# A change to a kernel

A Trainium2 kernel in raw Bass. Each change is traced through the code before it is run; then its result is given, and at the end why.

## The inputs

From the reference program:

~~~python
D_MODEL = 1024
BATCH = 1
SEQ = 1024
DEPTH = 1
MIX_W = D_MODEL
M_HEADS = 4
M_HEAD_DIM = MIX_W // (2 * M_HEADS)
M_W = M_HEADS * M_HEAD_DIM
M_CHUNK = 128
CONV_K = 5
N_GATE = 4 * M_HEADS
A_HEADS = 4
A_V_DIM = (MIX_W - M_W) // A_HEADS
A_NOPE = A_V_DIM
A_ROPE = A_NOPE // 2
A_W = A_HEADS * A_V_DIM
Q_LORA = 3 * D_MODEL // 8
KV_LORA = D_MODEL // 4
ROPE_BASE = 10000.0
Q_BLOCK = 128
N_GROUPS = 4
EXP_PER_GROUP = 8
N_EXPERTS = N_GROUPS * EXP_PER_GROUP
TOP_K = 2
D_EXPERT = D_MODEL // 2
MOE_BLOCK = 128
POS_OFFSET_MAX = 1024
LN_EPS = 1e-5
RMS_EPS = 1e-6
IN_SIZES = (M_W, M_W, M_W, M_W, N_GATE, Q_LORA, KV_LORA, A_ROPE)
N_IN = 4 * M_W + N_GATE + Q_LORA + KV_LORA + A_ROPE
kernel_name = 'hymba_mlstm_mla_hmoe_deepnorm_encoder'
_drawn_inputs = setup_inputs
def setup_inputs(seed: int = 0) -> dict:
    key = jax.random.key(seed)
    ks = iter(jax.random.split(key, 48))
    f32 = jnp.float32
    L, D = DEPTH, D_MODEL
    beta = (8.0 * DEPTH) ** -0.25
    def nrm(shape, scale):
        return scale * jax.random.normal(next(ks), shape, f32)
    x = nrm((BATCH, SEQ, D), 1.0)
    c = nrm((BATCH, D), 1.0)
    positions = (jnp.arange(SEQ, dtype=jnp.int32)[None, :]
                 + jax.random.randint(next(ks), (BATCH, 1), 0, POS_OFFSET_MAX, dtype=jnp.int32))
    fb = jnp.linspace(3.0, 6.0, M_HEADS, dtype=f32)
    zb = jnp.zeros((M_HEADS,), f32)
    gate_base = jnp.stack([zb, fb, zb, fb])
    return {
        'x': x,
        'c': c,
        'positions': positions,
        'w_ada': nrm((L, D, 6 * D), 0.5 * D ** -0.5),
        'b_ada': nrm((L, 6 * D), 0.02),
        'w_in': nrm((L, D, N_IN), D ** -0.5),
        'conv_w': nrm((L, CONV_K, 2 * M_W), CONV_K ** -0.5),
        'conv_b': nrm((L, 2 * M_W), 0.02),
        'gate_b': gate_base[None] + nrm((L, 4, M_HEADS), 0.1),
        'mh_norm_g': 1.0 + nrm((L, M_W), 0.02),
        'q_norm_g': 1.0 + nrm((L, Q_LORA), 0.02),
        'kv_norm_g': 1.0 + nrm((L, KV_LORA), 0.02),
        'w_uq': nrm((L, Q_LORA, A_HEADS * (A_NOPE + A_ROPE)), Q_LORA ** -0.5),
        'w_ukv': nrm((L, KV_LORA, A_HEADS * (A_NOPE + A_V_DIM)), KV_LORA ** -0.5),
        'attn_norm_g': 1.0 + nrm((L, A_W), 0.02),
        'w_out': nrm((L, MIX_W, D), beta * MIX_W ** -0.5),
        'ln1_g': 1.0 + nrm((L, D), 0.02),
        'ln1_b': nrm((L, D), 0.02),
        'w_rg': nrm((L, D, N_GROUPS), D ** -0.5),
        'b_rg': nrm((L, N_GROUPS), 0.01),
        'w_re': nrm((L, D, N_EXPERTS), D ** -0.5),
        'b_re': nrm((L, N_EXPERTS), 0.01),
        'w_gate': nrm((L, N_EXPERTS, D, D_EXPERT), D ** -0.5),
        'w_up': nrm((L, N_EXPERTS, D, D_EXPERT), D ** -0.5),
        'w_down': nrm((L, N_EXPERTS, D_EXPERT, D), beta * D_EXPERT ** -0.5),
        'ln2_g': 1.0 + nrm((L, D), 0.02),
        'ln2_b': nrm((L, D), 0.02),
    }
def setup_inputs(seed=0):
    import zlib
    import numpy as np
    out = dict(_drawn_inputs(seed))
    spreads = {}
    factors = {'conv_b': 8.0,
     'mh_norm_g': 22.0,
     'q_norm_g': 8.0,
     'kv_norm_g': 4.097,
     'attn_norm_g': 14.253,
     'b_rg': 8.0,
     'b_re': 5.828,
     'ln2_g': 7.73,
     'ln2_b': 7.83}
    for name, (base, spread) in spreads.items():
        noise = np.random.default_rng([zlib.crc32(name.encode()), seed]).standard_normal(out[name].shape)
        drawn = base * np.exp(spread * noise) if base else spread * noise
        out[name] = jnp.asarray(drawn.astype(out[name].dtype))
    for name, factor in factors.items():
        out[name] = (out[name] * factor).astype(out[name].dtype)
    return out
~~~

## The kernel

This version passes the check below. Parts that the changes do not touch are left out, as marked.

~~~python
from contextlib import ExitStack, contextmanager
import numpy as np
import concourse.bass as bass
from concourse import mybir
F32 = mybir.dt.float32
I32 = mybir.dt.int32
ALU = mybir.AluOpType
ACT = mybir.ActivationFunctionType
AX = mybir.AxisListType.X
P = 128
D = 1024
T = 1024
TT = T // P
KD = D // P
# ... lines 15 to 19 left out
FE = 512
KF = FE // P
# ... lines 22 to 25 left out
ASCALE = (HD + RO) ** -0.5
BIG = 1e30
EARLY = 2 * D // 512
GATED = 4
LATE = 4 * D // 512 - GATED
OOB = 4096
LC = 32
LB = NB * P
# ... lines 34 to 39 stand in the diff
C_IM99 = C_SEL + H * P
C_INV = C_IM99 + 32
C_IOTA = C_INV + 32
C_PCOL = C_IOTA + P
C_END = C_PCOL + 1
def constants():
# ... lines 46 to 52 left out
    c[:, C_ONE:C_ONE + P] = 1
# ... lines 54 to 56 left out
    c[::32, C_SUM:C_SUM + P] = 1
# ... lines 58 to 66 left out
        self.eng, self.sem, self.n, self.off = eng, sem, 0, 0
# ... lines 68 to 87 left out
class Kernel:
    def __init__(self, nc, ins, out):
        self.nc, self.i, self.out = nc, ins, out
        self.ctx = ExitStack()
        self.live = []
        self.scratch_dram()
    def sb(self, name, shape, dt=F32, ctx=None):
        return (ctx or self.ctx).enter_context(self.nc.sbuf_tensor(name, shape, dt))
    def sem(self, name):
        self.live.append(self.nc.alloc_semaphore(name=name))
        return self.live[-1]
# ... lines 99 to 102 left out
    def scratch_dram(self):
        d = lambda n, s, dt=F32: self.nc.dram_tensor(n, s, dt, kind="Internal").ap()
        self.u2d = d("u2_rows", (T, D))
        self.x1d = d("x1_rows", (T, D))
        self.ybuf = d("expert_rows", (2 * T, D))
        self.md = d("m_rows_by_head", (2, H, T))
        self.ad, self.bd = d("a_rows_by_head", (2 * H * T,)), d("log_f_sums", (2 * TT * H,))
    def build(self):
        nc = self.nc
        with self.ctx:
            self.ps = self.ctx.enter_context(nc.psum_tensor("ps", [P, 8, 512], F32))
            self.cst = self.sb("cst", [P, C_END])
# ... lines 115 to 120 stand in the diff
                self.tab = self.sb("sin_cos", [P, 2, TT, 32], ctx=mix)
                self.lat_g = self.sb("lat_g", [P, QL // P + KVL // P], ctx=mix)
# ... lines 123 to 125 left out
                by_tile = lambda at, n: self.lat_in[:, TT * at:TT * (at + n)].rearrange("p (t n) -> p t n", t=TT)
                self.cq, self.ckv, self.kr = by_tile(0, QL), by_tile(QL, KVL), by_tile(QL + KVL, RO)
                self.gt = self.sb("gates", [P, TT, 16], ctx=mix)
                self.uT = self.sb("uT", [P, KD, T], ctx=mix)
# ... lines 130 to 136 stand in the diff
                        self.project_tokens()
                    self.qkT = self.sb("qkT", [P, 8, T], ctx=up)
                    self.project_channels(up)
                    self.mlstm(up)
# ... lines 141 to 148 left out
            self.g2, self.b2 = self.sb("ln2_g", [P, D]), self.sb("ln2_b", [P, D])
            self.experts()
    def c(self, at, n=P, parts=P):
        return self.cst[0:parts, at:at + n]
    def project_tokens(self):
        nc, ps, cst, mod = self.nc, self.ps, self.cst, self.mod
# ... lines 155 to 165 left out
        w_ada = self.i["w_ada"].rearrange("(p k) n -> p k n", k=KD)
# ... lines 167 to 170 left out
        ca, wt = self.ca, self.wt
        cols = [(0, 512), (512, 512), (1024, 400), (1424, 320)]
        with ExitStack() as x, nc.Block() as block:
            cc = self.sb("c_cols", [P, KD], ctx=x)
            brow = self.sb("b_ada_rows", [32, P], ctx=x)
            part = mod[:, 4, :].rearrange("p (j n) -> p j n", j=2)
            modc = self.sb("mod_cols", [P, 2, KD], ctx=x)
            xs = self.sb("x_tiles", [P, 2, D], ctx=x)
            xn = self.sb("x_normed_tiles", [P, 2, D], ctx=x)
# ... lines 180 to 184 left out
            SH, SC = 0, 1
            @block.sync
            def _(sp):
                sp.dma_start(cc[:], self.i["c"].rearrange("(p k) -> p k", k=KD)).then_inc(s_c, 16)
                sp.dma_start(xs[:, 0], x_t[0]).then_inc(s_x[0], 16)
                for n in range(EARLY):
                    sp.dma_start(w[n], w_ada[:, :, n * 512:n * 512 + 512]).then_inc(s_w[n], 16)
# ... lines 192 to 205 left out
            def _(dve):
# ... lines 207 to 221 left out
                def modulated(t):
                    dve.wait_ge(s_tr, t + 1)
                    for k in range(4, KD):
                        op = nc.vector.tensor_scalar(self.uT[:, k, t * P:(t + 1) * P], ps[:, 1, (k - 4) * P:(k - 3) * P],
                                                     modc[:, SC, k:k + 1], modc[:, SH, k:k + 1], ALU.mult, ALU.add)
                    op.then_inc(s_ud, 1)
# ... lines 228 to 251 left out
            def _(act):
                with nc.allow_non_contiguous_dma("one column of ones"):
                    act.dma_start(cst[:, C_ID:C_ID + P], self.i["consts"][:, C_ID:C_ID + P]).then_inc(s_const, 16)
                    act.dma_start(cst[:, C_SUM:C_SUM + 1], self.i["consts"][:, C_SUM:C_SUM + 1]).then_inc(s_const, 16)
                act.dma_start(brow[:], self.i["b_ada"][0:32 * P].rearrange("(a n) -> a n", n=P)).then_inc(s_brow, 16)
                act.wait_ge(s_c, 16)
                nc.scalar.activation(ca[:], cc[:], ACT.Silu).then_inc(s_cact, 1)
                def partial(n):
# ... lines 260 to 262 left out
                    nc.scalar.copy(part[:, n % 2], ps[:, 2 + n % 2, :]).then_inc(s_part, 1)
# ... lines 264 to 266 left out
                def modulated(t):
                    act.wait_ge(s_tr, t + 1)
                    for k in range(4):
                        op = nc.scalar.activation(self.uT[:, k, t * P:(t + 1) * P], ps[:, 0, k * P:(k + 1) * P], ACT.Identity,
                                                  bias=modc[:, SH, k:k + 1], scale=modc[:, SC, k:k + 1])
                    op.then_inc(s_ua, 1)
# ... lines 273 to 275 left out
                def latents(t):
                    act.wait_ge(s_g[3], t + 1)
                    nc.scalar.copy(self.ckv[:, t, :], ps[:, 5, 0:256])
                    nc.scalar.copy(self.kr[:, t, :], ps[:, 5, 256:320]).then_inc(s_e[3], 1)
# ... lines 280 to 351 left out
    def project_channels(self, up):
        nc, ps = self.nc, self.ps
# ... lines 354 to 379 left out
        w_ada = self.i["w_ada"].rearrange("(p k) n -> p k n", k=KD)
        with ExitStack() as x, nc.Block() as block:
# ... lines 382 to 394 left out
            rows = self.sb("a_rows", [H, 2, T], ctx=x)
# ... lines 396 to 411 left out
            def _(sp):
# ... lines 413 to 431 left out
                sp.dma_start(rows[:], self.ad.rearrange("(d h x) -> h d x", d=2, h=H)).then_inc(s_rows, 16)
# ... lines 433 to 439 left out
                sp.dma_start(self.md.rearrange("d h t -> h d t"), rows[:]).then_inc(s_mst, 16)
# ... lines 441 to 444 left out
                for d in range(2):
                    at = d * (TT - 1) * P
                    sp.dma_start(self.mb0[:, d], self.md[d][:, at:at + P].partition_broadcast(P)).then_inc(self.s_mb[d][0], 16)
                sp.dma_start(self.w_late0, w_ada[:, :, EARLY * 512:EARLY * 512 + PC]).then_inc(self.s_lw[0], 16)
            @block.gpsimd
            def _(pool):
                nc.gpsimd.memset(step[:], 0.0).then_inc(s_zero, 1)
                pool.wait_ge(s_mg, 16)
                nc.gpsimd.tensor_tensor(self.hm[:], self.hm[:], mg.unsqueeze(1).to_broadcast([P, TT, H * HD]), ALU.mult).then_inc(s_gm, 1)
                pool.wait_ge(s_gm, 1)
            @block.tensor
            def _(pe):
                m_ = nc.tensor
# ... lines 458 to 478 left out
                m_.transpose(ps[0:64, 5, 0:P], ahc[:].rearrange("p d h c -> p (d h c)"), self.c(C_ID)).then_inc(s_at, 1)
# ... lines 480 to 482 left out
                m_.transpose(ps[:, 6, 0:64], mT[:], self.cst[0:64, C_ID:C_ID + 64]).then_inc(s_mc, 1)
# ... lines 484 to 490 left out
            def _(act):
# ... lines 492 to 497 left out
                a.activation(flat(nf[:]), flat(nf[:]), ACT.Ln, bias=1.0).then_inc(s_l, 1)
# ... lines 499 to 503 left out
                for c in range(7):
# ... lines 505 to 508 left out
                    a.copy(raw[:, j, 2:T + 2], ps[:, 2 * j:2 * j + 2, :].rearrange("p a b -> p (a b)")).then_inc(s_raw[j], 1)
# ... lines 510 to 513 left out
                a.copy(raw[:, 1, 2:T // 2 + 2], ps[:, 2, :]).then_inc(s_lraw, 1)
# ... lines 515 to 520 left out
                a.copy(raw[:, 1, T // 2 + 2:T + 2], ps[:, 3, :]).then_inc(s_lraw, 1)
# ... lines 522 to 525 left out
            def _(dve):
# ... lines 527 to 581 left out
                def convolved_last():
                    dve.wait_ge(s_act[1], 3)
                    for n, (t0, t1) in enumerate(SPLIT):
                        dve.wait_ge(s_lraw, n + 1)
                        part = acc[:, 1, t0:t1]
# ... lines 587 to 603 left out
                def maxima():
                    dve.wait_ge(s_rows, 48)
                    st = step[:].rearrange("h d c t -> h d (c t)")
                    v.tensor_tensor_scan(rows[:, 0, :], st[:, 0, :], rows[:, 0, :], 0.0, ALU.add, ALU.max).then_inc(s_M, 1)
                    v.tensor_tensor_scan(rows[:, 1, :][:, ::-1], st[:, 1, :][:, ::-1], rows[:, 1, :][:, ::-1], 0.0, ALU.add, ALU.max).then_inc(s_M, 1)
# ... lines 609 to 638 left out
    def mlstm(self, up):
        nc, ps = self.nc, self.ps
        N = ("mm", "w", "a", "sc", "kt", "p", "kw", "q", "o", "cm", "h", "cn")
        S = {n: [self.sem(f"ml_{n}{d}") for d in range(2)] for n in N}
# ... lines 643 to 649 stand in the diff
        self.s_gg, self.s_wkv = [self.sem(f"lat_g_loaded{j}") for j in range(2)], self.sem("w_ukv_loaded")
        self.wkv = self.mod[:, 0:2, :]
        with ExitStack() as x, nc.Block() as block:
# ... lines 653 to 655 left out
            cst8 = sb("Caug", [P, 2, H, HD + 1])
            den = sb("den", [P, 2, H])
# ... lines 658 to 664 stand in the diff
            cols = lambda i, d: slice(chunk(i, d) * P, (chunk(i, d) + 1) * P)
            @block.sync
            def _(sp):
                def modulation(n):
                    if n > 1:
                        sp.wait_ge(s_lp, n - 1)
                    at = EARLY * 512 + n * PC
                    sp.dma_start(w_late[n % 2], w_ada[:, :, at:at + PC]).then_inc(s_lw[n % 2], 16)
# ... lines 673 to 677 left out
                def bias(r):
                    at = EARLY * 512 + r * D
                    sp.dma_start(late_rows[r], self.i["b_ada"][at:at + D].partition_broadcast(P)).then_inc(s_lb[r], 16)
                maxima(*HALVES[2])
                maxima(*HALVES[3])
                bias(0)
                modulation(1)
# ... lines 685 to 699 stand in the diff
                a = nc.scalar
                def decays(i, d):
# ... lines 702 to 705 left out
                    for h in range(H):
                        op = a.activation(ab[:, d, h, :], mb[i % 2][:, d, h, :], ACT.Exp, bias=self.mext[:, d, c + 1, h:h + 1], scale=-1.0)
                    op.then_inc(S["a"][d], 1)
                    act.wait_ge(S["mm"][d], i + 1)
                    for h in range(H):
                        op = a.activation(w[:, d, h, :], w[:, d, h, :], ACT.Exp, bias=self.acol[:, d, c, h:h + 1], scale=-1.0)
# ... lines 712 to 724 left out
                keys(0, 1)
                decays(1, 0)
# ... lines 727 to 736 stand in the diff
            def _(pe):
                t = nc.tensor
# ... lines 739 to 781 left out
                def partial(n):
# ... lines 783 to 785 left out
                    for k in range(KD):
                        j = 32 * (k % 4)
                        m = t.matmul(ps[j:j + 32, 7, 0:PC], self.ca[:, k:k + 1].to_broadcast([P, 32]), w_late[n % 2][:, k, :], start=k < 4, stop=k >= 4)
                    m.then_inc(s_lp, 1)
                def spread(n):
                    pe.wait_ge(s_lpc, n + 1)
                    t.matmul(ps[:, 7, PC:2 * PC], self.c(C_SUM), part[:], start=True, stop=True).then_inc(s_ls, 1)
                scores(0, 0)
                key_turns(0, 0)
                scores(0, 1)
                partial(0)
                key_turns(0, 1)
# ... lines 798 to 810 stand in the diff
                ch = Chain(dve, s_v)
                po = ps[:, 3:5, 0:2 * hn].rearrange("p b (h e) -> p b h e", h=2)
                def masked(i, d):
# ... lines 814 to 816 left out
                    v.tensor_tensor(w[:, d], mb[i % 2][:, d], self.c((C_MFW, C_MBW)[d]).unsqueeze(1).to_broadcast([P, H, P]), ALU.add).then_inc(S["mm"][d], 1)
# ... lines 818 to 827 left out
                def rows(i, d):
# ... lines 829 to 835 left out
                    v.tensor_tensor(self.hdir[:, d, c:c + 1, :].rearrange("p a (b h e) -> p (a b) h e", b=2, h=2),
                                    po[:, :, :, 0:HD], den4.to_broadcast([P, 2, 2, HD]), ALU.mult).then_inc(S["h"][d], 1)
# ... lines 838 to 847 left out
                def modulated(k):
                    if k % 4 == 0:
                        dve.wait_ge(s_lb[k // 4], 16)
                    dve.wait_ge(s_ls, k + 1)
                    v.scalar_tensor_tensor(out=late(k), in0=ps[:, 7, PC:2 * PC], scalar=0.0 if k // 4 == 1 else 1.0, in1=late(k),
                                           op0=ALU.add, op1=ALU.add).then_inc(s_late, 1)
                masked(0, 0)
                masked(0, 1)
                v.memset(cst8[:], 0.0).then_inc(s_c0, 1)
                dve.wait_ge(s_c0, 1)
                weighted(0, 0)
# ... lines 859 to 865 stand in the diff
                    rows(i, d)
# ... lines 867 to 873 stand in the diff
            self.attend()
    def latent_projections(self, at):
        nc, ps = self.nc, self.ps
# ... lines 877 to 880 left out
        self.qnT = self.sb("qnT", [P, TT + 1, H, P], ctx=at)
        self.qrT = self.sb("qrT", [P, TT + 1, 2, P], ctx=at)
        self.knT = self.sb("knT", [P, H, T], ctx=at)
        self.krT = self.sb("krT", [P, T], ctx=at)
        self.va = self.sb("va", [P, TT, H * HD], ctx=at)
        s_cen, s_sq, s_var, s_std = (self.sem(n) for n in ("mln_centred", "mln_squared", "mln_var", "mln_std"))
        NL = QL // P + KVL // P
        with ExitStack() as x, nc.Block() as block:
# ... lines 889 to 894 left out
            bc = lambda ap: ap.unsqueeze(2).to_broadcast([P, H, HD])
# ... lines 896 to 908 left out
            def _(dve):
# ... lines 910 to 913 left out
                def norm(t):
                    dve.wait_ge(s_tr, t + 1)
                    ch.link(v.tensor_tensor(tn[:, 0:QL].unsqueeze(1), self.cq[:, bass.ds(t, 1), :],
                                            self.rlat[:, 0, bass.ds(t, 1)].unsqueeze(2).to_broadcast([P, 1, QL]), ALU.mult))
                    v.tensor_tensor(tn[:, QL:QL + KVL].unsqueeze(1), self.ckv[:, bass.ds(t, 1), :],
                                    self.rlat[:, 1, bass.ds(t, 1)].unsqueeze(2).to_broadcast([P, 1, KVL]), ALU.mult).then_inc(s_n, 1)
# ... lines 920 to 962 left out
            def _(act):
# ... lines 964 to 966 left out
                def key_tile(t):
                    act.wait_ge(s_tr, t + 1)
                    a.copy(tn[:, QL + KVL:].rearrange("p (a b c) -> p a b c", a=1, b=2), self.kr2[:, bass.ds(t, 1)]).then_inc(s_kr, 1)
                def turned(t, j):
# ... lines 971 to 974 left out
                    a.copy(self.krT[:, bass.ds(t * P, P)], ps[:, NL // 4, (NL % 4) * P:(NL % 4 + 1) * P]).then_inc(s_tre, 1)
                def copies(t):
                    act.wait_ge(s_qn, t + 1)
                    a.copy(self.qnT[:, bass.ds(t, 1)], ps[:, 2, :].rearrange("p (a h t) -> p a h t", a=1, h=H)).then_inc(s_qne, 1)
                    act.wait_ge(s_va, t + 1)
                    a.copy(self.va[:, bass.ds(t, 1), :], ps[:, 5, :].rearrange("p (a n) -> p a n", a=1)).then_inc(s_vae, 1)
                    act.wait_ge(s_qrt, t + 2)
                    a.copy(self.qrT[:, bass.ds(t, 1)], ps[:, 6, 0:2 * P].rearrange("p (a b t) -> p a b t", a=1, b=2)).then_inc(s_qrte, 1)
# ... lines 983 to 1005 left out
            def _(pe):
                m_ = nc.tensor
# ... lines 1008 to 1056 left out
    def attend(self):
        nc, ps = self.nc, self.ps
        s_q, s_S, s_nm, s_p, s_t, s_td, s_ta, s_o, s_oe, s_v = (self.sem(n) for n in (
            "q_tile", "pair_scores", "neg_max", "probs", "probs_turned", "pT_dve", "pT_act", "attn_out", "attn_copied", "att_dve"))
        with ExitStack() as x, nc.Block() as block:
# ... lines 1062 to 1073 left out
            def _(pe):
                m_ = nc.tensor
# ... lines 1076 to 1114 left out
            def _(act):
                a = nc.scalar
                a.copy(qs[:], self.qnT[:, 0])
                a.copy(qrs[:], self.qrT[:, 0]).then_inc(s_q, 1)
                def exponent(n, j):
                    act.wait_ge(s_nm, n + 1)
                    a.activation(pb[:, j, :], ps[:, 2 * j:2 * j + 2, :].rearrange("p a b -> p (a b)"), ACT.Exp,
                                 bias=nm[:, j:j + 1], scale=ASCALE, accum_out=rs[:, j:j + 1]).then_inc(s_p, 1)
                def turned(n, j):
                    act.wait_ge(s_t, n + 1)
                    if j == 0:
                        a.copy(pT[:, 0, 4:8, :], ps[:, 5, :].rearrange("p (k t) -> p k t", k=4)).then_inc(s_ta, 1)
                    else:
                        a.copy(pT[:, 1].rearrange("p k t -> p (k t)"), ps[:, 4:6, :].rearrange("p a b -> p (a b)")).then_inc(s_ta, 1)
                with act.Fori(0, TT) as t:
                    for g in range(2):
# ... lines 1131 to 1134 left out
                        if g == 0:
                            act.wait_ge(s_S, t * 2 + 2)
                            a.copy(qs[:], self.qnT[:, bass.ds(t + 1, 1)].rearrange("p a h t -> p (a h) t"))
                            a.copy(qrs[:], self.qrT[:, bass.ds(t + 1, 1)].rearrange("p a h t -> p (a h) t")).then_inc(s_q, 1)
# ... lines 1139 to 1172 left out
    def output_projection(self):
        nc, ps, mod = self.nc, self.ps, self.mod
# ... lines 1175 to 1182 left out
        with ExitStack() as x, nc.Block() as block:
# ... lines 1184 to 1221 left out
            def _(act):
# ... lines 1223 to 1227 left out
                def turned(t):
                    for half in range(2):
# ... lines 1230 to 1232 left out
                        a.copy(hT[:, t % 2, 4 * half:4 * half + 4, :].rearrange("p k t -> p (k t)"), ps[:, half, :]).then_inc(s_hT, 1)
# ... lines 1234 to 1239 left out
                def u2_turned(t):
                    for half in range(2):
# ... lines 1242 to 1244 left out
                        a.copy(uT[:, 4 * half:4 * half + 4].rearrange("p k t -> p (k t)"), ps[:, 4 + half, :]).then_inc(s_uT, 1)
                def logits(t):
                    act.wait_ge(s_l, t + 1)
                    a.copy(self.lg[:, t, :], ps[:, 6, 0:NG + E]).then_inc(s_le, 1)
# ... lines 1249 to 1269 left out
            def _(pe):
                m_ = nc.tensor
# ... lines 1272 to 1322 left out
            def _(dve):
# ... lines 1324 to 1346 left out
                for t in range(TT):
                    for half in range(2):
                        cs = slice(half * 512, half * 512 + 512)
                        dve.wait_ge(s_y, 2 * t + half + 1)
                        v.tensor_tensor(z[:, cs], ps[:, 2 + half, :], mod[:, 2, cs], ALU.mult).then_inc(s_ye, 1)
# ... lines 1352 to 1363 left out
                    gained(x1[:, t, :], mod[:, 4, :])
# ... lines 1365 to 1367 left out
                    for half in range(2):
                        ks = slice(4 * half, 4 * half + 4)
                        v.scalar_tensor_tensor(out=u2[:, t % 2, half * 512:half * 512 + 512].rearrange("p (k q) -> p q k", k=4), in0=by_k(z[:])[:, :, ks],
                                               scalar=ve[:, 1, 1:2], in1=by_k(mod[:, 3, :])[:, :, ks], op0=ALU.mult, op1=ALU.add).then_inc(s_u, 1)
                    dve.wait_ge(s_u, 2 * t + 2)
    def experts(self):
        nc, ps, ctx = self.nc, self.ps, self.ctx
        s_v, s_d, s_e, s_d2, s_e2, s_A, s_rank, s_cols, s_rows, s_tbl = (self.sem(n) for n in (
            "rt_dve", "g_shifted", "g_exp", "e_gap", "e_exp", "assigned", "ranked", "table_columns", "table_rows", "block_table_ready"))
        s_ids, s_hot, s_map, s_asg, s_lasg, s_first = (self.sem(n) for n in (
# ... lines 1378 to 1381 left out
            "slots_cleared", "slots_gathered", "x_turned", "xT_copied", "gate_product", "up_product", "gate_silu", "h_ready", "hid_turned", "hidT_ready",
            "down_product", "y_gated", "y_scattered"))
# ... lines 1384 to 1389 stand in the diff
        wd_d = self.i["w_down"].rearrange("e (k p) f -> e p k f", p=P)
        yq = self.ybuf.rearrange("r (q d) -> (r q) d", q=4)
        Q = D // 4
# ... lines 1393 to 1399 left out
        with ExitStack() as x, nc.Block() as block:
            sb = lambda n, s, dt=F32: self.sb(n, s, dt, ctx=x)
            wg, wu = sb("w_gate_sb", [P, 2, KD, FE]), sb("w_up_sb", [P, 2, KD, FE])
            wd = sb("w_down_sb", [P, 2, KF, D])
            lwg, lwu, lwd = sb("light_gate_sb", [P, KD, FE]), sb("light_up_sb", [P, KD, FE]), sb("light_down_sb", [P, KF, D])
            xg = sb("x_slots", [P, D])
# ... lines 1406 to 1408 left out
            ys = sb("y_slots", [P, D])
            xl = sb("light_x", [LC, D])
# ... lines 1411 to 1424 left out
            at_col = [buf[:, 0:TT * NCOL].rearrange("p (t c) -> p t c", t=TT) for buf in (sg, h)]
# ... lines 1426 to 1445 left out
            z = wd[:].rearrange("p a k d -> p (a k) d")
            pairs = [buf.rearrange("p (t k d) -> p t k d", k=2, d=D) for buf in (
# ... lines 1448 to 1464 stand in the diff
                    le = entry(sp, 6, b, E - 1)
                    sp.wait_ge(s_lG, b + 1)
                    sp.wait_ge(s_xt, b + 1)
                    sp.dma_start(lwg[:], wg_d[bass.ds(le, 1)].rearrange("a p k f -> p (a k) f")).then_inc(s_lgu, 16)
                    sp.dma_start(lwu[:], wu_d[bass.ds(le, 1)].rearrange("a p k f -> p (a k) f")).then_inc(s_lgu, 16)
                    sp.wait_ge(s_lY, b + 1)
                    sp.dma_start(lwd[:], wd_d[bass.ds(le, 1)].rearrange("a p k f -> p (a k) f")).then_inc(s_ld, 16)
                    new = entry(sp, 3, b, 1)
                    with sp.If(new > 0):
# ... lines 1474 to 1476 left out
                        for j, (src, dst) in enumerate(((wg_d, wg), (wu_d, wu), (wd_d, wd))):
                            sp.wait_ge(s_w[j], landed)
                            sp.wait_ge(s_used[j], b + 1)
                            buf = (w + 2 * j + 1) % 2
                            sp.dma_start(dst[:, bass.ds(buf, 1)].rearrange("p a k f -> p (a k) f"),
# ... lines 1482 to 1494 left out
            def _(pool):
# ... lines 1496 to 1522 left out
                pool.wait_ge(s_asg, 1)
# ... lines 1524 to 1542 left out
            def _(pe):
                m_ = nc.tensor
                ident = self.c(C_ID)
                def turn():
                    for k in range(KD):
                        m = m_.transpose(ps[:, k // 4, (k % 4) * P:(k % 4 + 1) * P], xg[:, k * P:(k + 1) * P], ident)
                    m.then_inc(s_xt, 1)
                def turn_light(bank):
                    for k in range(KD):
                        m = m_.transpose(ps[:, bank, k * LC:(k + 1) * LC], xl[:, k * P:(k + 1) * P], self.cst[0:LC, C_ID:C_ID + LC])
# ... lines 1553 to 1555 left out
                m_.matmul(ps[:, 1, 0:TT * E], self.c(C_ONE), Af, start=True, stop=True).then_inc(s_rank, 1)
                m_.matmul(ps[:, 0, 0:TT * E], self.c(C_US), Af, start=True, stop=False)
                for t in range(TT - 1):
# ... lines 1559 to 1564 stand in the diff
                        m = m_.matmul(ps[:, 3, 0:NCOL], at_row[k][:, t, :], at_col[k][:, t, :], start=k + t == 0, stop=k == 1 and t == TT - 1)
                m.then_inc(s_map, 1)
                pe.wait_ge(s_cols, 1)
                for j in range(5):
                    m = m_.matmul(ps[:, 2, j * NB:(j + 1) * NB], col[:, j:j + 1].to_broadcast([P, P]), self.c(C_ID, NB), start=True, stop=True)
                m.then_inc(s_rows, 1)
                pe.wait_ge(s_tbl, 7)
                n = count(pe)
                for s in (s_G, s_U, s_Y, s_ht, s_lG, s_lY, s_lht):
                    pe.sem_inc(s, 1)
                for s in s_w:
# ... lines 1576 to 1580 left out
                with turns(pe, n) as b:
                    w = entry(pe, 1, b, E)
                    buf = w % 2
                    pe.wait_ge(s_xT, b + 1)
                    for dst, wt, s, s_done, bank in ((s_sg, wg, s_w[0], s_G, 2), (s_h, wu, s_w[1], s_U, 3)):
                        pe.wait_ge(dst, b + 1)
                        pe.wait_ge(s, w * 16 + 16)
                        for k in range(KD):
                            m = m_.matmul(ps[:, bank, :], xT[:, k, :], wt[:, bass.ds(buf, 1), k, :].rearrange("p a f -> p (a f)"),
# ... lines 1590 to 1594 left out
                    def light_gate_up(ks):
                        for k in ks:
                            for j in range(4):
                                m = m_.matmul(ps[j * LC:(j + 1) * LC, 7, 0:HF], xlT[:, k, :],
                                              (lwg, lwu)[j // 2][:, k, (j % 2) * HF:(j % 2 + 1) * HF], start=k == 0, stop=k == KD - 1)
                        return m
                    def down(half, ks):
                        for k in ks:
                            m = m_.matmul(ps[:, 5 + half, :], hT[:, k, :],
                                          wd[:, bass.ds(buf, 1), k, half * 512:half * 512 + 512].rearrange("p a f -> p (a f)"),
# ... lines 1605 to 1611 left out
                    for k in range(KF):
                        m = m_.transpose(ps[:, 4, k * P:(k + 1) * P], h[:, k * P:(k + 1) * P], ident)
# ... lines 1614 to 1623 left out
                    for c in range(2):
                        m = m_.transpose(ps[:, 4, c * 2 * LC:(c + 1) * 2 * LC], hl[64:P, c * P:(c + 1) * P], self.cst[64:P, C_ID + 64:C_ID + P])
# ... lines 1626 to 1630 left out
                    for k in range(KF):
                        for j in range(4):
                            m = m_.matmul(ps[j * LC:(j + 1) * LC, 4, 256:256 + Q], hlT[:, k % 2, (k // 2) * LC:(k // 2 + 1) * LC],
                                          lwd[:, k, j * Q:(j + 1) * Q], start=k == 0, stop=k == KF - 1)
                    m.then_inc(s_lY, 1)
                    down(1, range(KF // 2, KF)).then_inc(s_Y, 1)
                def residual(t):
# ... lines 1638 to 1640 left out
                    for half in range(2):
                        m_.matmul(sums(t, half), al[:], x1[:, t, half * 512:half * 512 + 512], start=True, stop=False)
                def rows_of_experts(t):
                    pe.wait_ge(s_y[t], 16)
                    pe.wait_ge(s_dg, 2 * t + 2)
                    for k in range(2):
                        for half in range(2):
                            m = m_.matmul(sums(t, half), dg[:, t % 2, k, :], yt(t)[:, k, half * 512:half * 512 + 512], start=False, stop=k == 1)
# ... lines 1649 to 1665 left out
            def _(act):
                a = nc.scalar
                ident = self.c(C_ID)
                a.mul(al[:], ident, ALPHA).then_inc(s_al, 1)
                act.wait_ge(s_d, 1)
# ... lines 1671 to 1676 stand in the diff
                act.wait_ge(s_xt, 1)
                a.copy(xT[:].rearrange("p k t -> p (k t)"), ps[:, 0:2, :].rearrange("p a b -> p (a b)")).then_inc(s_xT, 1)
                act.wait_ge(s_lxt, 1)
                a.copy(xlT[:].rearrange("p k t -> p (k t)"), ps[:, 7, 0:KD * LC]).then_inc(s_lxT, 1)
                with turns(act, n) as b:
# ... lines 1682 to 1685 left out
                    a.copy(xT[:].rearrange("p k t -> p (k t)"), ps[:, 0:2, :].rearrange("p a b -> p (a b)")).then_inc(s_xT, 1)
# ... lines 1687 to 1690 left out
                    a.copy(xlT[:].rearrange("p k t -> p (k t)"), ps[:, 0, 0:KD * LC]).then_inc(s_lxT, 1)
# ... lines 1692 to 1703 left out
            def _(dve):
# ... lines 1705 to 1707 left out
                b3 = lambda ap, n: ap.unsqueeze(2).to_broadcast([P, TT, n])
                im4 = self.c(C_IM99, NG).unsqueeze(1).to_broadcast([P, TT, NG])
                im32 = self.c(C_IM99, E).unsqueeze(1).to_broadcast([P, TT, E])
                lk(v.tensor_tensor(self.lg[:], self.lg[:], self.br[:].unsqueeze(1).to_broadcast([P, TT, NG + E]), ALU.add))
# ... lines 1712 to 1719 left out
                lk(v.tensor_tensor(em[:].rearrange("p t (g e) -> p t g e", g=NG), e32.rearrange("p t (g e) -> p t g e", g=NG),
                                   gx[:, 2].unsqueeze(3).to_broadcast([P, TT, NG, EG]), ALU.add))
# ... lines 1722 to 1765 left out
                def one_hots(k):
                    iota = lambda n: self.c(C_IOTA, n).unsqueeze(1).to_broadcast([P, TT, n])
# ... lines 1768 to 1796 left out
                v.tensor_scalar(tok[:], smap[:, 0:NB], 1, None, ALU.arith_shift_right).then_inc(s_asg, 1)
# ... lines 1798 to 1804 left out
                dve.wait_ge(s_rows, 1)
                row = lambda j: ps[0:1, 2, j * NB:(j + 1) * NB]
                for at, j in ((0, 0), (6, 1), (1, 2), (3, 3), (2, 4)):
                    v.tensor_copy(tbl[:, at], row(j)).then_inc(s_tbl, 1)
                v.tensor_scalar(tbl[:, 5], row(2), 16.0, 16.0, ALU.mult, ALU.add).then_inc(s_tbl, 1)
                v.tensor_tensor(tbl[:, 4, 0:1], bend[0:1, E - 1:E], lend[0:1, E - 1:E], ALU.max).then_inc(s_tbl, 1)
                dve.wait_ge(s_tbl, 7)
# ... lines 1812 to 1817 stand in the diff
                with turns(dve, n) as b:
                    dve.wait_ge(s_U, b + 2)
# ... lines 1820 to 1834 left out
                    v.tensor_tensor(ys[:].rearrange("p (a d) -> p a d", a=2), ps[:, 5:7, :], self.gate2[:].rearrange("p (a d) -> p a d", a=2), ALU.mult).then_inc(s_yd, 1)
                cb = Chain(dve, s_cv)
                dve.wait_ge(self.s_again, 32)
                for t in range(TT):
                    j, bank = t % 2, SUM_BANKS[t % 4]
                    rows = ps[:, bank:bank + 2, :].rearrange("p a b -> p (a b)")
# ... lines 1841 to 1845 left out
                    v.scalar_tensor_tensor(out=z[:, t], in0=rows, scalar=mv[:, 0:1], in1=self.g2[:], op0=ALU.subtract, op1=ALU.mult).then_inc(s_read, 1)
# ... lines 1847 to 1850 left out
SHAPES = {
    "x": (T, D), "c": (D,), "positions": (T,), "w_ada": (D, 6 * D), "b_ada": (6 * D,), "w_in": (D, 2768), "conv_w": (5, D), "conv_b": (D,),
    "gate_b": (16,), "mh_norm_g": (512,), "q_norm_g": (QL,), "kv_norm_g": (KVL,), "w_uq": (QL, 768), "w_ukv": (KVL, 1024), "attn_norm_g": (512,),
    "w_out": (D, D), "ln1_g": (D,), "ln1_b": (D,), "w_rg": (D, NG), "b_rg": (NG,), "w_re": (D, E), "b_re": (E,),
    "w_gate": (E, D, FE), "w_up": (E, D, FE), "w_down": (E, FE, D), "ln2_g": (D,), "ln2_b": (D,),
}
def kernel(**inputs):
# ... lines 1858 to 1863 left out
    out = nc.dram_tensor("out_rows", (T, D), F32, kind="ExternalOutput").ap()
# ... lines 1865 to 1867 left out
~~~

## The check

Each version is built for the chip and then run in the instruction-level simulator with its race detector on. The run must end, and the outputs must be finite and agree with the reference within bounds. A version can fail by a data race, a semaphore race, a deadlock, NaN or inf, wrong values, a read of memory that it has not written, or a refusal by the build. The simulator fills memory that was never written with NaN and refuses most reads of bytes that still belong to an earlier tile.

## Change 1, to the kernel above

~~~diff
--- before.py
+++ after.py
@@ -34,6 +34,8 @@
 NSLOT = LB + NB * LC
 NCOL = NSLOT // P
 PC = 256
+IN_MIX = 3 * D // PC
+IN_ROUTING = D // PC
 C_ID, C_UFW, C_UBW, C_E127, C_E0, C_ONE, C_MFW, C_MBW, C_US = (i * P for i in range(9))
 C_SUM = 9 * P
 C_SEL = 10 * P
@@ -115,6 +117,7 @@
             self.gate2 = self.sb("gate2", [P, D])
             self.lg = self.sb("logits", [P, TT, NG + E])
             self.br = self.sb("b_router", [P, NG + E])
+            self.ca = self.sb("c_act", [P, KD])
             with ExitStack() as mix:
                 self.mod = self.sb("mod", [P, 5, D], ctx=mix)
                 self.rlat = self.sb("lat_rstd", [P, 2, TT], ctx=mix)
@@ -130,7 +133,6 @@
                 with ExitStack() as up:
                     self.vaug = self.sb("vaug", [P, TT, H, HD + 1], ctx=up)
                     with ExitStack() as first:
-                        self.ca = self.sb("c_act", [P, KD], ctx=up)
                         self.wt = self.sb("w_in_tok", [P, KD, NTOK], ctx=first)
                         self.s_wqk = [self.sem(f"w_qk_loaded{j}") for j in range(2)]
                         self.w_qk = self.mod[:, 2:4, :].rearrange("p j (k n) -> p j k n", k=KD)
@@ -643,7 +645,7 @@
         s_mb = self.s_mb
         s_v, s_c0 = self.sem("ml_dve"), self.sem("ml_state0")
         s_lw = self.s_lw
-        s_lb = [self.sem(f"b_ada_late_loaded{r}") for r in range(4)]
+        s_lb = [self.sem(f"b_ada_late_loaded{r}") for r in range(3)]
         s_lp, s_lpc, s_ls, s_late = (self.sem(n) for n in ("late_partial", "late_partial_copied", "late_spread", "late_ready"))
         w_ada = self.i["w_ada"].rearrange("(p k) n -> p k n", k=KD)
         self.hdir = self.uT[:].rearrange("p (d a) (c n) -> p d (a c) n", d=2, c=2)
@@ -658,7 +660,7 @@
             hn = HD + 1
             w_late = [self.w_late0, sb("w_ada_late", [P, KD, PC])[:]]
             part = sb("late_partial", [P, PC])
-            late_rows = [self.mod[:, 2, :], self.mod[:, 3, :], self.mod[:, 4, :], self.gate2[:]]
+            late_rows = [self.mod[:, 2, :], self.mod[:, 3, :], self.mod[:, 4, :]]
             late = lambda n: late_rows[n // 4][:, n % 4 * PC:(n % 4 + 1) * PC]
             HALVES = [(i, d) for i in range(TT) for d in range(2)]
             chunk = lambda i, d: i if d == 0 else TT - 1 - i
@@ -685,15 +687,16 @@
                 maxima(*HALVES[4])
                 maxima(*HALVES[5])
                 for k in range(len(HALVES) - 2):
-                    modulation(k + 2)
+                    if k + 2 < IN_MIX:
+                        modulation(k + 2)
                     if k + 6 < len(HALVES):
                         maxima(*HALVES[k + 6])
-                    if k % 4 == 1 and k // 4 < 3:
+                    if k % 4 == 1 and k // 4 < 2:
                         bias(k // 4 + 1)
                 with nc.allow_non_contiguous_dma("gains with a channel to a partition"):
                     sp.dma_start(self.lat_g[:, 0:QL // P], self.i["q_norm_g"].rearrange("(k p) -> p k", p=P)).then_inc(self.s_gg[0], 16)
                     sp.dma_start(self.lat_g[:, QL // P:], self.i["kv_norm_g"].rearrange("(k p) -> p k", p=P)).then_inc(self.s_gg[1], 16)
-                sp.wait_ge(s_lp, len(HALVES) - 1)
+                sp.wait_ge(s_lp, IN_MIX)
                 sp.dma_start(self.wkv, self.i["w_ukv"].rearrange("(k p) n -> p k n", p=P)).then_inc(self.s_wkv, 16)
             @block.scalar
             def _(act):
@@ -727,10 +730,11 @@
                 for k in range(len(HALVES)):
                     if k + 3 < len(HALVES):
                         decays(*HALVES[k + 3])
-                    act.wait_ge(s_lp, k + 1)
-                    if k > 0:
-                        act.wait_ge(s_ls, k)
-                    a.copy(part[:], ps[:, 7, 0:PC]).then_inc(s_lpc, 1)
+                    if k < IN_MIX:
+                        act.wait_ge(s_lp, k + 1)
+                        if k > 0:
+                            act.wait_ge(s_ls, k)
+                        a.copy(part[:], ps[:, 7, 0:PC]).then_inc(s_lpc, 1)
                     if k + 2 < len(HALVES):
                         keys(*HALVES[k + 2])
             @block.tensor
@@ -798,13 +802,14 @@
                 pe.wait_ge(s_c0, 1)
                 for k, (i, d) in enumerate(HALVES):
                     outer(i, d)
-                    if k > 0:
+                    if 0 < k < IN_MIX:
                         partial(k)
                     memory(i, d)
                     if k + 2 < len(HALVES):
                         scores(*HALVES[k + 2])
                         key_turns(*HALVES[k + 2])
-                    spread(k)
+                    if k < IN_MIX:
+                        spread(k)
             @block.vector
             def _(dve):
                 v = nc.vector
@@ -859,7 +864,7 @@
                 weighted(0, 1)
                 masked(1, 0)
                 for k, (i, d) in enumerate(HALVES):
-                    if k > 0:
+                    if 0 < k <= IN_MIX:
                         modulated(k - 1)
                     if k + 3 < len(HALVES):
                         masked(*HALVES[k + 3])
@@ -867,7 +872,6 @@
                     state(i, d)
                     if k + 2 < len(HALVES):
                         weighted(*HALVES[k + 2])
-                modulated(len(HALVES) - 1)
     def attention(self):
         with ExitStack() as at:
             self.latent_projections(at)
@@ -1384,6 +1388,9 @@
         s_lgu, s_ld, s_lxg, s_lxt, s_lxT, s_lG, s_lsg, s_lh, s_lht, s_lhT, s_lY, s_lyd, s_lout = (self.sem(f"light_{n}") for n in (
             "gate_up_loaded", "down_loaded", "gathered", "x_turned", "xT_copied", "gate_up_product", "silu", "h_ready", "hid_turned", "hidT_ready",
             "down_product", "y_copied", "y_scattered"))
+        s_wl, s_bl = self.sem("w_ada_gate2_loaded"), self.sem("b_ada_gate2_loaded")
+        s_gp, s_gpc, s_gs, s_g2 = (self.sem(n) for n in ("gate2_partial", "gate2_partial_copied", "gate2_spread", "gate2_ready"))
+        w_ada = self.i["w_ada"].rearrange("(p k) n -> p k n", k=KD)
         s_yfree, s_lyfree, s_gq = self.sem("y_slots_free"), self.sem("light_y_free"), self.sem("gate2_quarters_ready")
         wg_d = self.i["w_gate"].rearrange("e (p k) f -> e p k f", p=P)
         wu_d = self.i["w_up"].rearrange("e (p k) f -> e p k f", p=P)
@@ -1448,17 +1455,26 @@
                 wu[:].rearrange("p a k f -> p (a k f)"), lwg[:].rearrange("p k f -> p (k f)"), lwu[:].rearrange("p k f -> p (k f)"))]
             yt = lambda t: pairs[0][:, t] if t < 4 else pairs[t // 2 - 1][:, t % 2]
             sums = lambda t, half: ps[:, SUM_BANKS[t % 4] + half, :]
+            w_late = [buf.rearrange("p k n -> p (k n)")[:, j * KD * PC:(j + 1) * KD * PC].rearrange("p (k n) -> p k n", k=KD)
+                      for buf in (lwg[:], lwu[:]) for j in range(2)]
+            gpart = lwd[:].rearrange("p k d -> p (k d)")[:, 0:IN_ROUTING * PC].rearrange("p (i n) -> p i n", n=PC)
+            gbias = lwd[:].rearrange("p k d -> p (k d)")[0:1, D:2 * D]
             s_used = (s_G, s_U, s_Y)
             count = lambda eng: eng.value_load(tbl[0:1, 4, 0:1], min_val=1, max_val=NB - 1)
             entry = lambda eng, row, b, hi: eng.value_load(tbl[0:1, row, bass.ds(b, 1)], min_val=0, max_val=hi)
             @block.sync
             def _(sp):
+                at = 5 * D
+                for i in range(IN_ROUTING):
+                    sp.dma_start(w_late[i], w_ada[:, :, at + i * PC:at + (i + 1) * PC]).then_inc(s_wl, 16)
+                sp.dma_start(gbias, self.i["b_ada"][at:at + D].rearrange("(a n) -> a n", a=1)).then_inc(s_bl, 16)
                 sp.dma_start(self.g2[:], self.i["ln2_g"].partition_broadcast(P)).then_inc(self.s_again, 16)
                 sp.dma_start(self.b2[:], self.i["ln2_b"].partition_broadcast(P)).then_inc(self.s_again, 16)
                 sp.wait_ge(s_first, 1)
                 first = sp.value_load(first_e[0:1, 0:1], min_val=0, max_val=E - 1)
                 for j, (src, dst) in enumerate(((wg_d, wg), (wu_d, wu), (wd_d, wd))):
                     sp.dma_start(dst[:, 1], src[bass.ds(first, 1)].rearrange("a p k f -> p (a k) f")).then_inc(s_w[j], 16)
+                sp.wait_ge(s_gs, IN_ROUTING)
                 sp.wait_ge(s_tbl, 7)
                 n = count(sp)
                 with turns(sp, n) as b:
@@ -1559,6 +1575,17 @@
                     m = m_.matmul(ps[:, 0, (t + 1) * E:TT * E].rearrange("p (t e) -> p t e", e=E), self.c(C_ONE),
                                   A[:, t:t + 1, :].to_broadcast([P, TT - 1 - t, E]), start=False, stop=t == TT - 2)
                 m.then_inc(s_rank, 1)
+                pe.wait_ge(s_wl, 16 * IN_ROUTING)
+                pe.wait_ge(s_bl, 16)
+                for i in range(IN_ROUTING):
+                    for k in range(KD):
+                        j = 32 * (k % 4)
+                        m = m_.matmul(ps[j:j + 32, 4 + i, 0:PC], self.ca[:, k:k + 1].to_broadcast([P, 32]), w_late[i][:, k, :], start=k < 4, stop=k >= 4)
+                    m.then_inc(s_gp, 1)
+                for i in range(IN_ROUTING):
+                    pe.wait_ge(s_gpc, i + 1)
+                    m_.matmul(ps[:, 4 + i, PC:2 * PC], self.c(C_SUM), gpart[:, i, :], start=True, stop=False)
+                    m_.matmul(ps[:, 4 + i, PC:2 * PC], self.c(C_ONE, P, 1), gbias[:, i * PC:(i + 1) * PC], start=False, stop=True).then_inc(s_gs, 1)
                 for k in range(2):
                     pe.wait_ge(s_hot, k + 1)
                     for t in range(TT):
@@ -1671,6 +1698,12 @@
                 a.activation(gx[:, 1], gx[:, 1], ACT.Exp).then_inc(s_e, 1)
                 act.wait_ge(s_d2, 1)
                 a.activation(eg[:], eg[:], ACT.Exp).then_inc(s_e2, 1)
+                for i in range(IN_ROUTING):
+                    act.wait_ge(s_gp, i + 1)
+                    a.copy(gpart[:, i, :], ps[:, 4 + i, 0:PC]).then_inc(s_gpc, 1)
+                for i in range(IN_ROUTING):
+                    act.wait_ge(s_gs, i + 1)
+                    a.activation(self.gate2[:, i * PC:(i + 1) * PC], ps[:, 4 + i, PC:2 * PC], ACT.Identity, bias=1.0).then_inc(s_g2, 1)
                 act.wait_ge(s_tbl, 7)
                 n = count(act)
                 act.sem_inc(s_sg, 1)
@@ -1812,6 +1845,7 @@
                 n = count(dve)
                 for s in (s_h, s_yd, s_lh, s_lyd):
                     dve.sem_inc(s, 1)
+                dve.wait_ge(s_g2, IN_ROUTING)
                 for q in range(4):
                     v.tensor_copy(gate2q[q * LC:(q + 1) * LC, :], self.gate2[q * LC:(q + 1) * LC, q * Q:(q + 1) * Q]).then_inc(s_gq, 1)
                 dve.wait_ge(s_gq, 4)
~~~

### Trace

1. Hunks in order.
   - Constants: `IN_MIX = 3 * D // PC` = 12, `IN_ROUTING = D // PC` = 4.
   - `self.ca` [P, 8] moves from the `up` context to the whole-kernel context.
   - mlstm: `s_lb` has 3 entries and `late_rows` 3 rows. Load, bias, partial, copy, spread and `modulated` are limited to 12 pieces, and the final `modulated(15)` goes.
   - experts: six semaphores; views `w_late` on `lwg`/`lwu`, `gpart` and `gbias` on `lwd`.
   - sp: five loads, and a wait on `s_gs`.
   - PE: 32 partial matmuls and 8 spread matmuls in banks 4 to 7.
   - ACT: 4 copies to `gpart`, 4 activations to `gate2`.
   - DVE: a wait on `s_g2` before `gate2q`.

2. mlstm counts. PE runs `partial(0)` before the loop and then k = 1..11 through `if 0 < k < IN_MIX`, so `s_lp` ends at 12. ACT copies for k = 0..11, so `s_lpc` = 12. Spreads run for k = 0..11, so `s_ls` = 12. DVE runs `modulated(k - 1)` for k = 1..12, which is pieces 0..11. At k = 12 it waits `s_ls >= 12`, met by `spread(11)` in PE trip 11. The sp wait `sp.wait_ge(s_lp, IN_MIX)` is met.

3. Loads. `modulation(0)` is the earlier prefetch into `w_late0`, `modulation(1)` precedes the loop, and the loop gives 2..11. Biases are `bias(0)`, `bias(1)` at k = 1 and `bias(2)` at k = 5; k = 9 has k // 4 = 2 and is excluded. `modulated(11)` uses `s_lb[2]`. Rows 2D, 3D and 4D stay here; 5D, the gate2 row, moves.

4. Does a removed wait carry some other order? On sp, `maxima(k + 6)` ends at k = 9, where `modulation(11)` still runs, so its pacing is unchanged. On ACT the removed waits begin at k = 12, after `decays(15)`, and only the calls `keys(14)` and `keys(15)` come after them.

5. On DVE, trip 13 loses a wait on `spread(12)`, but `rows(13)` consumes `outer(13)`, a later PE result. On PE, `memory(12)` and later lose whatever `partial` waited for. Their own waits lie in lines 739 to 781, which are left out. `rows` still issues `.then_inc(S["h"][d], 1)`, a signal available for the reuse of `po`. No printed line shows a loss.

6. Lifetime of `ca`. It is written under the same name by `nc.scalar.activation(ca[:], cc[:], ACT.Silu)`, and its storage now outlives `mix`. Eight floats are 32 bytes; later phases grow by that amount, and the total cannot be formed from the printed lines.

7. New views. `lwg` holds 8 * 512 = 4096 floats per partition, and one piece needs 8 * 256 = 2048, so two fit in each buffer and four in the two. `lwd` is [P, 4, 1024]: `gpart` takes floats 0..1023 and `gbias` takes 1024..2047 on partition 0, disjoint. Source columns 5 * 1024 + i * 256 end at 6144, the width of `w_ada`. Other aliases of these buffers during routing may lie in lines 1411 to 1445, left out; the printed `at_col` uses `sg` and `h`, and `z` uses `wd`.

8. DMA completion. Four loads raise `s_wl` to 64 and PE waits for 16 * 4 = 64, so only the full sum is tested. `s_bl` has one load and one threshold. The skill's warning about intermediate values of a shared DMA semaphore does not bite.

9. Arithmetic. For k = 0..3 each quadrant j = 0, 32, 64, 96 is started, and k = 4..7 accumulate there. The quadrants are independent zero regions. After the copy, `C_SUM` has ones in rows 0, 32, 64, 96, so the spread sums the four parts onto all partitions. The second matmul has K = 1: `cst[0:1]` ones [1, 128] against `gbias` [1, 256], adding the bias to every row. ACT adds 1.0. The old code used scalar 1.0 for k // 4 = 3, so the value agrees.
   - The spread's start clears bank bits, but no open group remains there.
   - A float bias of 1.0 is already used by the `ACT.Ln` call.

10. Does `gpart` hold unwritten bytes? All four quadrants of ps[:, 4+i, 0:256] were written, and each copy covers all partitions. PE waits `s_gpc >= i + 1` before reading slice i. No.

11. Deadlock test. PE reaches the new matmuls after the rank matmuls. ACT reaches `s_gp` after `s_e2`, whose input needs nothing of the ranking. PE then waits on ACT copies, which wait only on PE partials already issued. sp issues its loads before any wait. DVE waits on `s_g2` after the table; ACT produces it without needing the table. sp waits `s_gs`, which needs neither `s_tbl` nor expert weights. No cycle.

12. Reuse of light buffers. In trip 0 sp loads `lwg` after `s_lG >= 1`, raised early by `pe.sem_inc`, which by itself is not a completion signal. But `sp.wait_ge(s_gs, IN_ROUTING)` stands before, and the fourth `s_gs` is attached to the last gate2 matmul, after every read of `w_late`, `gpart` and `gbias`. ACT's writes to `gpart` precede those matmuls through `s_gpc`. The loads of `lwg`, `lwu` and `lwd` are ordered.

13. PSUM banks during routing. Rank uses 0 and 1, the table map 3, the rows 2; the new work uses 4..7. ACT reads bank 4+i only after the PE signal for that bank, and the spread of that bank waits for the copy. Inside the turn loop, banks 4 to 6 are written after `pe.wait_ge(s_xT, b + 1)`, and ACT's first `s_xT` comes after its gate2 activations on a strict FIFO. These close.

14. Bank 7 before the loop? ACT's `ps[:, 7, 0:KD * LC]` copy shows a light transpose into bank 7, columns 0..255, ahead of the turns. ACT's gate2 read of piece 3 takes columns 256..511 of that bank. PE does not visibly wait on `s_g2`; its calls are in lines 1576 to 1580, left out. The bytes are disjoint, so no value can be damaged by address. By the skill, a simultaneous access to one bank and quadrant would collide. Between the last spread and that transpose PE must finish 16 map matmuls, `s_cols`, `s_rows`, seven table writes and a gather, while ACT needs one short activation. Overlap in time is remote, but no printed wait excludes it.

15. DVE reads `gate2` only after `dve.wait_ge(s_g2, IN_ROUTING)`, four increments on the activations themselves. That covers both `gate2q` and the products in the turns.

16. Weighing: counts, values, lifetimes and buffer reuse close. The riskiest new access by bytes is the overlay on `lwg`/`lwd`, closed by `sp.wait_ge(s_gs, IN_ROUTING)`. The remaining doubt is bank 7, where bytes are disjoint and the times far apart; it would count only if the check judges whole banks by order alone. A pass is the likelier forecast, with a data race as the alternative.

Verdict before the run: it passes the check (chance of passing: 66 in 100).

### Result

The version failed with a data race.

~~~text
PsumBankConflict: PSUM bank conflict (core 0): PE WRITE(ps) and the earlier Activation READ(ps) both use PSUM bank 7, partitions 0-31, and nothing orders them: the earlier instruction is Activation instruction #552 and engine PE is only synchronized with Activation instructions through #548.
Prior Instruction I-6421 : ACT Activation wait:S[gate2_spread]>=4 out=[dt.float32@gate2_set+768:[[1024, 128], [1, 256]]] in=[dt.float32@ps_set+3840:[[4096, 128], [1, 256]], 1, 1, 0] func=ActivationFunctionType.Identity  update:S[gate2_ready]++1
Current Instruction I-6051 :  PE Matmult wait:S[light_gathered]>=16 out=[dt.float32@ps_set+3584:[[4096, 128], [1, 32]]] in=[dt.float32@cst_set:[[1985, 32], [1, 32]], dt.float32@light_x_set:[[1024, 32], [1, 128]]] start_tensor_calc=True stop_tensor_calc=True is_transpose=True tile_size=(32, 128) tile_position=(0, 0) 
~~~

## Trying a fix

Step 14 found this: Activation instruction #552 waits for `gate2_spread` at 4 and reads from `ps` offset 3840; the PE transpose waiting on `light_gathered` writes at 3584, both in bank 7. PE is synchronized only through #548. It needs `s_g2` at `IN_ROUTING` before any light transpose.

~~~diff
--- before.py
+++ after.py
@@ -1597,4 +1597,5 @@
                 m.then_inc(s_rows, 1)
                 pe.wait_ge(s_tbl, 7)
+                pe.wait_ge(s_g2, IN_ROUTING)
                 n = count(pe)
                 for s in (s_G, s_U, s_Y, s_ht, s_lG, s_lY, s_lht):
~~~

The fourth `s_g2` increment sits on the activation that reads bank 7, so the wait orders all four gate2 reads before the light transpose and the turns. ACT needs only `s_gs` from spreads that PE has already issued, so no cycle forms, and DVE's wait on the same count is undisturbed. The remaining risk is a second fault behind this one, such as an alias of `lwg` or `lwd` in left-out lines. Chance of passing: 88 in 100.

The patched version passed the check.

The pass confirms that PE waiting for all four `s_g2` increments closes the reported conflict and that no hidden fault remained for this check; the patched version was not run on a chip. The wait cures the fault and keeps gate2's four pieces in routing. It gives up only the overlap of ACT's gate2 activations with PE's work after `s_tbl`, likely including the first turn of `xg`. That the new wait stands before the light transpose rests on left-out lines, since PE's calls there are not printed; the passing run bears it out.

## Why change 1 failed

Order has to be held for the bank and quadrant, not for the bytes: the Trainium skill's PSUM page says that a PE write and an ACT read in one bank and quadrant at the same time raise `PSUM_COLLISION`, even at disjoint columns. The missing order is therefore a real hazard. Whether the two overlap on a chip is not run; the table and the gather lie between them.

Before the change the gate2 row was finished in the block of `mlstm`, so the routing phase had no ACT read of it from PSUM. The printed ACT read of bank 7 there, the copy to `xlT`, follows `act.wait_ge(s_lxt, 1)`.

The trace in hindsight. Step 14 reached the exact pair, bank 7 and the missing wait, and then step 16 set it aside: "it would count only if the check judges whole banks by order alone". Elapsed time was weighed in place of order. The check runs with a race detector, and for PE and ACT in PSUM order has to be held for the bank and quadrant, so disjoint columns were no defence.

The printed waits give no such order, though lines left out could have held one. PE waits `s_gpc`, `s_hot`, `s_cols` and `s_tbl`, while DVE's wait on `s_g2` follows `dve.wait_ge(s_tbl, 7)`, so the table cannot carry ACT's completion back to PE. ACT's `s_lxT` comes after the light transpose and cannot order it. The message shows that the lines left out add no order.

Step 13 closed banks 4 to 6 by `s_xT`; the same search for a returning signal, made for bank 7, finds none in the printed lines before that transpose.

To carry over. When a change adds an access to PSUM by PE, ACT or DVE, look for the accesses by the other two engines before and after it, reads and writes alike, anywhere in the same bank and quadrant. A wait, a chain of waits or a barrier that drains both engines must order each pair. Disjoint columns or a long gap in time do not replace that order.
